# A change to a kernel

A Trainium2 kernel in raw Bass. Each change is traced through the code before it is run; then its result is given, and at the end why.

## The inputs

From the reference program:

~~~python
D_MODEL = 1024
BATCH = 1
SEQ = 256
DEPTH = 2
N_A_LAYERS = DEPTH // 2
N_B_LAYERS = DEPTH - N_A_LAYERS
CONV_WIDTH = 31
FOX_HEADS = 16
FOX_HEAD_DIM = D_MODEL // FOX_HEADS
MEM_LEN = 256
MEM_HEADS = 4
MEM_HEAD_DIM = D_MODEL // MEM_HEADS
D_FF = 4 * D_MODEL
Q_BLOCK = 128
RMS_EPS = 1e-6
LN_EPS = 1e-5
DEPTH_2 = 1
GLA_HEADS = 4
GLA_DK = D_MODEL // 16
GLA_DV = D_MODEL // 8
GLA_LOWRANK = 16
GLA_TAU = 16.0
GLA_CHUNK = 64
MOBA_HEADS = 4
MOBA_DH = 128
MOBA_BLOCK = 256
MOBA_TOPK = 3
MOBA_QCHUNK = 32
NUM_BUCKETS = 32
MAX_DISTANCE = 128
MAX_EXACT = NUM_BUCKETS // 2
D_FF_2 = 2816
FFN_RES = 0.5
EPS = 1e-6
N_MOD = 9
GLA_QK_W = GLA_HEADS * GLA_DK
GLA_V_W = GLA_HEADS * GLA_DV
MOBA_W = MOBA_HEADS * MOBA_DH
IN_SIZES = (GLA_QK_W, GLA_QK_W, GLA_V_W, GLA_LOWRANK, GLA_V_W, MOBA_W, MOBA_W, MOBA_W, D_MODEL, D_MODEL)
IN_WIDTH = sum(IN_SIZES)
_drawn_inputs = setup_inputs
def setup_inputs(seed=0):
    out = dict(first_inputs(seed))
    for name, value in second_inputs(seed + 1).items():
        if name != "x":
            out[name + "_2"] = value
    return out
def setup_inputs(seed=0):
    import zlib
    import numpy as np
    out = dict(_drawn_inputs(seed))
    spreads = {}
    factors = {'norm_mix_g': 2.958,
     'norm_mem_g': 8.0,
     'norm_memsrc_g': 8.0,
     'conv_pw1_b': 7.222,
     'conv_dw_b': 3.766,
     'conv_ln_g': 2.925,
     'conv_ln_b': 8.0,
     'kv_norm_g': 5.936,
     'b_ada_2': 6.522,
     'norm_ff1_2': 7.2,
     'norm_mix_2': 4.668,
     'b_gla_lr_2': 8.0,
     'gla_norm_2': 8.0,
     'rel_bias_2': 4.323,
     'norm_ff2_2': 7.532}
    for name, (base, spread) in spreads.items():
        noise = np.random.default_rng([zlib.crc32(name.encode()), seed]).standard_normal(out[name].shape)
        drawn = base * np.exp(spread * noise) if base else spread * noise
        out[name] = __import__('jax').numpy.asarray(drawn.astype(out[name].dtype))
    for name, factor in factors.items():
        out[name] = (out[name] * factor).astype(out[name].dtype)
    return out
~~~

## The kernel

This version passes the check below. Parts that the changes do not touch are left out, as marked.

~~~python
from contextlib import ExitStack
import numpy as np
import concourse.bass as bass
from concourse import mybir
F32 = mybir.dt.float32
F32R = mybir.dt.float32r
BF16 = mybir.dt.bfloat16
ACT = mybir.ActivationFunctionType
ALU = mybir.AluOpType
AX = mybir.AxisListType
P = 128
D = 1024
T = 256
KT = D // P
PAIRS = KT // 2
TT = T // P
# ... lines 17 to 20 left out
TAPS = 31
PAD = TAPS - 1
HEADS = 16
MEM_HEADS = 4
G_HEADS = 4
RMS_EPS = 1e-6
LN_EPS = 1e-5
RING = 4
# ... lines 29 to 31 left out
SEGMENT = KT
N_MOD = 9
HALF = D // 2
# ... lines 35 to 41 stand in the diff
    ("pw2_b", KT), ("kv", KT), ("final1", KT), ("ffa", KT), ("mixn", KT), ("ffb", KT),
    ("final2", KT), ("gla", 1), ("ada_b", N_MOD * KT), ("fgate", HEADS),
    ("rms_eps", 1), ("ln_eps", 1), ("eps_sq", 1),
# ... lines 45 to 52 left out
    def __init__(self, name, kind, chunks, elems, per_acc=1):
        self.name, self.kind, self.chunks, self.elems, self.per_acc = name, kind, chunks, elems, per_acc
        self.accs = chunks // per_acc
        self.native = name in NATIVE
def plan():
# ... lines 58 to 76 left out
    begun = {True: 0, False: 0}
# ... lines 78 to 83 left out
        if not s.native and s.name not in RESIDUALS + WHOLE + MEMORY:
# ... lines 85 to 102 left out
STAGE = {s.name: s for s in PLAN}
# ... lines 104 to 117 left out
    return 0 if name in FOLDED and p == LAST else p % 2
def fold_count(name, n):
    return 2 * FOLDED.index(name) + n
# ... lines 121 to 127 stand in the diff
ATTENTIONS = [("mem0", MEM_HEADS, MEM_HEADS), ("fox", HEADS, HEADS // 2), ("mem1", MEM_HEADS, MEM_HEADS),
              ("moba", G_HEADS, G_HEADS)]
ADA_STAGES = [("down0", range(14))] + [
# ... lines 131 to 134 left out
ADA_TILE = {slot: m for m, slot in enumerate(ADA_SLOTS)}
assert len(ADA_SLOTS) == N_MOD * KT
def elems_of(n):
    return next(s.elems for s in PLAN if not s.native and s.base <= n < s.base + s.chunks)
# ... lines 139 to 148 left out
    return sum(STAGE[n].accs for n in names[:names.index(stage)])
# ... lines 150 to 160 left out
def program(nc, dram, out):
    ctx = ExitStack()
    with ctx:
# ... lines 164 to 171 left out
        wsplit = place("wsplit", [P, RING, 2, KT * 256], F32R)
# ... lines 173 to 178 left out
        hA = place("hA", [P, KT, 2 * T], F32R)
# ... lines 180 to 196 left out
        def phased(name, shape, kb, dt=F32):
            return place(name, shape, dt, at=region + int(kb * KB))
# ... lines 199 to 201 left out
        gain_sq = place("gain_sq", [P, KT, P], at=hA_at)
        mem_h = [phased("mem_h0", [P, KT, T], 0), phased("mem_h1", [P, KT, T], 16)]
        mk0 = phased("mk0", [P, KT, T], 24)
# ... lines 205 to 210 stand in the diff
        onehot = place("onehot", [BUCKETS + 1, SKEW], at=hA_at + 12 * KB)
        onehot_r = place("onehot_r", [BUCKETS + 1, SKEW], F32R, at=hA_at + 14 * KB)
        relT = phased("relT", [BUCKETS + 1, G_HEADS], 57.96875)
# ... lines 214 to 256 left out
        acc = pb("acc", [P, 2, 2, 2 * T])
        score = pb("score", [P, 2, TT, T])
        turned = pb("turned", [P, TT, T])
        stat = pb("stat", [P, 2, T])
        skew_dram = nc.dram_tensor("skew_dram", (G_HEADS, P, SKEW), F32, kind="Internal").ap()
        spill_dram = nc.dram_tensor("spill_dram", (2, KT // 2, P, 2 * T), F32, kind="Internal").ap()
        sems = {}
        def S(name):
            if name not in sems:
                sems[name] = ctx.enter_context(nc.semaphore(name))
# ... lines 267 to 272 stand in the diff
            return mu[:] if name == "mem" else rstd[:]
        raw_loaded = [S(f"raw_loaded{i}") for i in range(RING)]
        spilled = [S(f"spilled{i}") for i in range(2)]
# ... lines 276 to 278 left out
        def groups(eng, n_chunks, body, unroll=RING, lead=0, tail=0, begun=0):
            first = lead
            last = max(first, (n_chunks - tail) // unroll * unroll)
            if last - first < 2 * unroll:
                first = last = begun
            for c in range(begun, first):
# ... lines 285 to 301 left out
        def _(sp):
            def load_x(p):
                sp.dma_start(x[:, 2 * p:2 * p + 2, :], dram["xT"][:, 2 * p:2 * p + 2, :]).then_inc(x_loaded[p], 16)
            def load_first(p):
                part = slice(2 * p * T, (2 * p + 2) * T)
                sp.dma_start(raw[:, 0, part], dram["pw1"][0, :, part]).then_inc(first_loaded[p], 16)
            def load(st, c, known):
                slot = (st.base + known) % RING
                n = st.ring + known - RING
                if n >= 0:
                    prev = next(s for s in PLAN if s.ring <= n < s.ring + s.chunks)
                    sp.wait_ge(S("native_done" if prev.native else "w_lo"), c + (st.ring - RING - prev.ring + prev.base + 1))
# ... lines 314 to 321 left out
            for c in range(1, RING):
                load(PLAN[0], c, c)
                if c == 1:
                    for tensor, name in ((taps, "taps"), (ident, "ident"), (onehot, "onehot"), (relT, "relT"),
                                         (mask_bf, "mask")):
                        sp.dma_start(tensor[:], dram[name]).then_inc(S("consts_loaded"), 16)
            sp.dma_start(mem_h[1][:], dram["memT"]).then_inc(S("mem_loaded"), 16)
# ... lines 329 to 355 left out
        def _(pe):
            def weights_ready(st, c):
                pe.wait_ge(S("w_hi"), c + (st.base + 1))
                pe.wait_ge(S("w_lo"), c + (st.base + 1))
            def acc_free(st, a, known_a):
                if st.name == "pw2" and known_a < 2:
                    pe.wait_ge(S("memory_kept"), 2 * KT - 1 + known_a)
                elif st.native and st.base + known_a >= KT + 2:
                    pe.wait_ge(S("memory_kept"), a + (st.base - KT - 1))
# ... lines 365 to 373 left out
            def native(name, h, ready=None, after=None, inside={}):
                st = STAGE[name]
                for c in range(st.chunks):
                    n = st.base + c
                    slot, par = n % RING, n % 2
                    if st.ring + c > 0:
                        pe.wait_ge(raw_loaded[slot], 16 * ((st.ring + c) // RING + 1))
                    acc_free(st, c, c)
                    for kt in range(KT):
                        if (c, kt) in inside:
                            inside[c, kt]()
                        if st.ring + c == 0 and kt % 2 == 0:
                            pe.wait_ge(first_loaded[kt // 2], 16)
                        if c == 0 and ready and kt in ready:
                            pe.wait_ge(*ready[kt])
                        for j in range(2):
                            w = raw[:, slot, kt * T:(kt + 1) * T]
                            lhs, rhs = (w[:, j * P:(j + 1) * P], h[:, kt, :])
                            if st.kind == "rows":
                                lhs, rhs = h[:, kt, j * P:(j + 1) * P], w
                            mm = nc.tensor.matmul(acc[:, par, j, 0:T], lhs, rhs, start=kt == 0, stop=kt == KT - 1)
# ... lines 395 to 408 stand in the diff
                            hi, lo = (hA[:, kt, i * T + tt * P:i * T + (tt + 1) * P] for i in range(2))
                            nc.tensor.matmul(dst, hi, w, start=kt == 0, stop=False, skip_group_check=True)
                            nc.tensor.matmul(dst, hi, lo_w, start=False, stop=False, skip_group_check=True)
                            mm = nc.tensor.matmul(dst, lo, w, start=False, stop=kt == KT - 1, skip_group_check=True)
                    mm.then_inc(S("chunk_done"), 1)
            def chunk_cols(st, slot, par, h, kts, cols_of, start, stop, ready):
                for i, kt in enumerate(kts):
# ... lines 416 to 418 left out
                    for j, at in cols_of(i):
                        mm = block_cols(acc[:, par, j, :], wsplit[:, slot, 0, at:at + P],
                                        wsplit[:, slot, 1, at:at + P], h(kt),
                                        start and i == 0, stop and i == len(kts) - 1)
                return mm
            def whole_tile(dst, w, lo_w, h, start, stop):
                nc.tensor.matmul(dst, w, h[:, 0, :], start=start, stop=False, skip_group_check=True)
                nc.tensor.matmul(dst, w, h[:, 1, :], start=False, stop=False, skip_group_check=True)
                return nc.tensor.matmul(dst, lo_w, h[:, 0, :], start=False, stop=stop, skip_group_check=True)
# ... lines 428 to 435 left out
            def open_part(name, h, c, p, ready, after=None):
# ... lines 437 to 442 left out
                for kt in (2 * p, 2 * p + 1):
                    for sem, value in ready.get(kt, []):
                        pe.wait_ge(sem, value)
                    for j in range(2):
                        at = kt * 2 * P + j * P
                        dst = open_acc(st, c)[:, j, :]
                        w, lo_w = wsplit[:, slot, 0, at:at + P], wsplit[:, slot, 1, at:at + P]
# ... lines 450 to 454 left out
                if p == PAIRS - 1:
                    mm.then_inc(S("chunk_done"), 1)
                    if after:
                        after(c)
            def linear(name, h, ready, after=None, steps=False, parts=False, begun=()):
                st = STAGE[name]
                h = h if callable(h) else tile_of(h)
                def body(c, known, half=None, pair=None, span=None):
# ... lines 463 to 523 left out
                    if ends:
                        mm.then_inc(S("chunk_done"), 1)
                        if after and (st.per_acc > 1 or known < RING or st.chunks < 3 * RING):
                            after(known)
                def part(c, p):
# ... lines 529 to 605 left out
            def residual(name, h, ready, norm, parts=(), begun=()):
# ... lines 607 to 609 left out
                def after(c):
# ... lines 611 to 723 left out
            def relative_biases(c):
                if c == 0:
                    pe.wait_ge(S("consts_loaded"), 16 * 5)
# ... lines 727 to 735 left out
            def ln_mean():
                pe.wait_ge(S("rel_copied"), G_HEADS)
                ln_sum(LN_MEAN)
            def ln_sum(folds):
                pe.wait_ge(S("ln_folded"), folds)
                for j in range(2):
                    mm = nc.tensor.matmul(stat[:, 0, :], ones[:], tsum[:, 0, j, :], start=j == 0, stop=j == 1)
# ... lines 743 to 752 stand in the diff
            residual("memo0", hM, memory_tiles(0), "ff0", begun=MEMORY_OPEN.values())
            linear("up0", hA, pair_ready(norm_base("ff0")))
            residual("down0", hid, {2 * c: [(S("up_lo"), c + 1)] for c in range(KF // 2)}, "fox")
            nb = norm_base("fox")
            def fox_chunk(name):
                ready = pair_ready(nb) if name == "k0" else pair_ready(nb + PAIRS) if name == "q0" else None
                return linear(f"fox{name}", hB if name[0] == "q" else hA, ready, steps=True)[1]
            _, fox_gates = linear("foxf", hA, None, steps=True)
# ... lines 761 to 921 left out
            def behind_mixing(stage):
                def after(c):
# ... lines 924 to 969 left out
        def _(act):
            def wait(sem, value):
                act.wait_ge(S(sem), value)
            def split_hi(st, c, known):
                n = st.base + known
                slot = n % RING
                act.wait_ge(raw_loaded[slot], (c - known) * (16 // RING) + 16 * (ring_of(n) // RING + 1))
                if n >= RING:
                    wait("chunk_done", c + (st.base - RING + 1))
                nc.scalar.activation(wsplit[:, slot, 0, 0:elems_of(n)], raw[:, slot, 0:elems_of(n)],
                                     ACT.Copy).then_inc(S("w_hi"), 1)
# ... lines 981 to 1019 left out
            def memory_out(name, dest, after=None):
                st = STAGE[name]
                for c in range(st.chunks):
                    n = st.base + c
                    wait("native_done" if st.native else "chunk_done", n + 1)
                    nc.scalar.activation(dest(c), acc[:, n % 2, :, 0:T], ACT.Copy).then_inc(S("memory_kept"), 1)
                    if after:
                        after(c)
# ... lines 1028 to 1039 left out
            def norm_hi(name, dest, which=0, shift=None, pairs=range(PAIRS)):
                nb = norm_base(name) + PAIRS * which
                for p in pairs:
# ... lines 1043 to 1048 left out
                    for j in range(2):
# ... lines 1050 to 1054 left out
                        last = nc.scalar.activation(dest[:, 2 * p + j, 0:T], tsum[:, p % 2, j, :], ACT.Identity,
                                                    bias=0.0 if shift is None else mod[:, at:at + 1])
# ... lines 1057 to 1125 left out
            def hidden_hi(name, dest):
                def post(c, known):
                    wait(f"{hidden_kind(name)}_r", c + (hidden_base(name) + 1))
                    par = (STAGE[name].acc_base + known) % 2
                    if dest is hid and name.startswith("up"):
                        out_ap = hid[:].rearrange("p (c j) t -> p c j t", j=2)[:, c, :, 0:T]
                        nc.scalar.activation(out_ap, tsum[:, par, :, :], ACT.Copy).then_inc(S(f"{hidden_kind(name)}_hi"), 1)
                    else:
                        nc.scalar.activation(dest[:, c, 0:T], tsum[:, par, 0, :],
                                             ACT.Copy).then_inc(S(f"{hidden_kind(name)}_hi"), 1)
# ... lines 1136 to 1152 left out
            def attention(name, scale, prob, probT, dest, leads=(), between={}):
# ... lines 1154 to 1157 left out
                def exps(h):
# ... lines 1159 to 1161 left out
                    for qt in range(TT):
                        at = 2 * h + qt
                        last = nc.scalar.activation(prob[:, h % 2, qt, :], score[:, h % 2, qt, :], ACT.Exp,
                                                    bias=small[:, 1, at:at + 1], scale=scale,
                                                    accum_out=small[:, 2, at:at + 1])
                    last.then_inc(S("att_exp"), 1)
                def out_hi(g):
                    wait("att_out", b + per_group * (g + 1))
                    nc.scalar.activation(dest(g * tiles, tiles), stat[:, 0:tiles, :], ACT.Copy).then_inc(S("att_hi"), 1)
# ... lines 1171 to 1176 left out
                for h in range(n_heads):
# ... lines 1178 to 1185 left out
                    nc.scalar.activation(dst, src, ACT.Copy).then_inc(S("att_turned"), 1)
# ... lines 1187 to 1196 left out
            def log_sigmoid(z, za_, zl_, sem, first):
# ... lines 1198 to 1200 left out
                nc.scalar.activation(zl_, za_, ACT.Exp, scale=-1.0).then_inc(S(sem + "_ln"), 1)
                wait(sem + "_ln", 2)
                nc.scalar.activation(za_, zl_, ACT.Ln, bias=1.0).then_inc(S(sem + "_ln"), 1)
# ... lines 1204 to 1210 left out
            nc.scalar.activation(rstd[:, 0:1], col("rms_eps"), ACT.Ln).then_inc(S("log_table"), 1)
            norm_root("mix0")
            def memory_gain(layer, kts):
                for kt in kts:
                    if layer == 0:
                        wait("mem_scaled", kt // 2 + 1)
                    else:
                        wait("mem_h", kt + 1)
                    nc.scalar.activation(mem_h[layer][:, kt, :], mem_h[1][:, kt, :], ACT.Copy,
                                         scale=col(f"src{layer}", kt)).then_inc(S("mem_h"), 1)
            def glu(c):
                wait("acc_summed", c + 1)
                nc.scalar.activation(upad[:, c, PAD:PAD + T], tsum[:, c % 2, 1, :], ACT.Sigmoid,
                                     bias=col("pw1_b", KT + c)).then_inc(S("pw1_sig"), 1)
                if c in (1, 2):
                    for into, p in ((aux[:, 0, :, :], 0), (aux[:, 1, :, :], 1)) if c == 1 else ((lowp[:], 3), (aux[:, 1, :, :], 2)):
# ... lines 1227 to 1229 left out
                        nc.scalar.activation(into, mem_h[1][:, 2 * p:2 * p + 2, :], ACT.Square).then_inc(S("norm_sq"), 1)
                elif c == 4:
                    log_table("mem")
# ... lines 1233 to 1240 stand in the diff
            last.then_inc(S("rel_spread"), 1)
            nc.scalar.activation(onehot_r[:], onehot[:], ACT.Copy).then_inc(S("rel_spread"), 1)
# ... lines 1243 to 1248 stand in the diff
                nc.scalar.activation(row, [turned, stat][c % 2][:].rearrange("p a t -> p (a t)"),
# ... lines 1250 to 1255 stand in the diff
                def after(c):
                    i = which * (KT // 2) + c
                    wait("memory_kept", KT + i + 1)
                    act.dma_start(spill_dram[which, c], spill[:, c % 2, :]).then_inc(spilled[c % 2], 16)
                    beside[which, c]()
                return after
# ... lines 1262 to 1268 left out
            def ln_squares(pairs):
                for p in pairs:
                    wait("ln_centred", p + 1)
                    if p >= 2:
                        wait("ln_folded", LN_MEAN + 1)
                    nc.scalar.activation(aux[:, p % 2, :, :], conv[:, 2 * p:2 * p + 2, :],
                                         ACT.Square).then_inc(S("ln_sq"), 1)
# ... lines 1276 to 1279 left out
            def ln_hi(p):
                wait("ln_r", p + 1)
                nc.scalar.activation(hM[:, 2 * p:2 * p + 2, 0:T], tsum[:, p % 2, :, :], ACT.Copy).then_inc(S("ln_hi"), 1)
            def ln_silu(p):
# ... lines 1284 to 1286 left out
                for j in range(2):
                    kt = 2 * p + j
                    nc.scalar.activation(aux[:, p % 2, j, :], conv[:, kt, :], ACT.Sigmoid,
                                         bias=col("ln_b", kt), scale=col("ln_g", kt))
                    last = nc.scalar.activation(tsum[:, p % 2, j, :], conv[:, kt, :], ACT.Identity,
                                                bias=col("ln_b", kt), scale=col("ln_g", kt))
                last.then_inc(S("ln_sig"), 1)
            def value_hi(c):
                split_hi(STAGE["memv1"], c, c)
            def pw2_hi(c):
                split_hi(STAGE["pw2"], c, c)
            def ln_table():
# ... lines 1299 to 1305 stand in the diff
                (1, 0): lambda: (ln_silu(3), ln_hi(2), ln_hi(3), pw2_hi(0)),
                (1, 1): lambda: pw2_hi(1),
                (1, 2): lambda: pw2_hi(2),
# ... lines 1309 to 1319 stand in the diff
                act.wait_ge(spilled[i], 16 * KT // 2)
            residual("pw2", "memq0", [hA])
            memory_attention(0, prob0, probT0, hM)
            residual("memo0", "ff0", [hA])
            feed_forward("up0")
            residual("down0", "fox", [hA])
            norm_hi("fox", hB, 1, pairs=[0, 1])
            s = STAGE["down0"]
            wait("chunk_done", s.base + s.chunks)
# ... lines 1329 to 1344 left out
            def fox_exps(h):
# ... lines 1346 to 1348 left out
                for qt in range(TT):
                    at = 2 * h + qt
                    last = nc.scalar.activation(prob1[:, h % 2, qt, :], score[:, h % 2, qt, :], ACT.Exp,
                                                bias=small[:, 1, at:at + 1], scale=1 / 8,
                                                accum_out=small[:, 2, at:at + 1])
                last.then_inc(S("att_exp"), 1)
            def fox_turned(h):
# ... lines 1356 to 1358 left out
                nc.scalar.activation(probT1[:, h % 2, :, :].rearrange("p a t -> p (a t)")[:, 0:T + P],
                                     turned[:].rearrange("p a t -> p (a t)")[:, 0:T + P],
                                     ACT.Copy).then_inc(S("att_turned"), 1)
# ... lines 1362 to 1364 left out
            for s in range(FOX_PAIRS):
# ... lines 1366 to 1375 left out
                nc.scalar.activation(fo[:, 0, s, :], stat[:, 0, :], ACT.Copy).then_inc(S("att_hi"), 1)
# ... lines 1377 to 1387 left out
            nc.scalar.activation(gain_sq[:], gain_sq[:], ACT.Identity, bias=col("rms_eps")).then_inc(S("gain_sq"), 1)
# ... lines 1389 to 1392 left out
            wait("chunk_done", s.base + s.chunks)
# ... lines 1394 to 1414 left out
            def behind_mixing(stage):
                def post(c, known):
# ... lines 1417 to 1422 left out
                    elif stage == "ingates" and c == VALUES_AT:
                        wait("gla_out", 1)
                        wait("og_silu", 1)
                        nc.scalar.activation(aux[:], score[:], ACT.Square).then_inc(S("gla_sq"), 1)
                        nc.scalar.activation(o_gla[:], score[:].rearrange("p a b t -> p (a b) t"),
                                             ACT.Copy).then_inc(S("gla_kept"), 1)
# ... lines 1429 to 1441 left out
            def gla_hi():
                wait("gla_o", 1)
                nc.scalar.activation(gl[:, :, 0:T], o_gla[:], ACT.Copy).then_inc(S("gla_hi"), 1)
# ... lines 1445 to 1462 left out
        def _(dve):
            V = nc.vector
            def wait(sem, value):
                dve.wait_ge(S(sem), value)
            AHEAD = RING - 1
            def split_lo(st, c, known):
                n = st.base + known
                slot = n % RING
                wait("w_hi", c + (st.base + 1))
                e = elems_of(n)
                V.tensor_tensor(wsplit[:, slot, 1, 0:e], raw[:, slot, 0:e], wsplit[:, slot, 0, 0:e].bitcast(F32),
                                ALU.subtract).then_inc(S("w_lo"), 1)
            def total(st, a, known_a, dest=None, width=T):
# ... lines 1476 to 1532 left out
            def add_to_x(name, gain=None, bias=None, operand=None):
                st = STAGE[name]
                n = LAST * TILEWISE.index(name) if name not in OPEN else 0
                def add(a, ka, part, scalars, op):
# ... lines 1537 to 1703 left out
            def lo_of(name, dest, pair):
                def lo(c, known):
                    wait(f"{hidden_kind(name)}_hi", c + (hidden_base(name) + 1))
                    par = (STAGE[name].acc_base + known) % 2
                    if pair:
                        d = hid[:].rearrange("p (c j) t -> p c j t", j=2)[:, c, :, :]
                        V.tensor_tensor(d[:, :, T:2 * T], tsum[:, par, :, :], d[:, :, 0:T].bitcast(F32),
                                        ALU.subtract).then_inc(S(f"{hidden_kind(name)}_lo"), 1)
                    else:
                        V.tensor_tensor(dest[:, c, T:2 * T], tsum[:, par, 0, :], dest[:, c, 0:T].bitcast(F32),
                                        ALU.subtract).then_inc(S(f"{hidden_kind(name)}_lo"), 1)
# ... lines 1715 to 1751 left out
            def attention(name, scale, prob, dest, leads=(), between={}):
# ... lines 1753 to 1756 left out
                def largest(h):
                    wait("att_scores", b + h + 1)
                    V.tensor_reduce(small[:, 0, 2 * h:2 * h + 2], score[:, h % 2, :, :], AX.X, ALU.max).then_inc(S("att_max"), 1)
# ... lines 1760 to 1769 left out
                def out_lo(g):
                    wait("att_hi", gb + g + 1)
                    V.tensor_tensor(dest(1, g * tiles, tiles), stat[:, 0:tiles, :],
                                    dest(0, g * tiles, tiles).bitcast(F32), ALU.subtract).then_inc(S("att_lo"), 1)
# ... lines 1774 to 1806 left out
            V.memset(upad[:, :, 0:PAD], 0.0).then_inc(S("pad_ready"), 1)
            wait("cols_loaded", 16)
            for p in range(PAIRS):
                dve.wait_ge(x_loaded[p], 16)
                for j in range(2):
                    kt = 2 * p + j
                    last = V.tensor_scalar(pw1_h[:, kt, :], x[:, kt, :], col("mix0", kt), None, ALU.mult)
                last.then_inc(S("pw1_h"), 1)
            for i, (into, part) in enumerate(((aux[:, 0, :, :], aux[:, 1, :, :]), (tsum[:, 0, :, :], tsum[:, 1, :, :]),
# ... lines 1816 to 1819 left out
                V.tensor_tensor(into, into, part, ALU.add).then_inc(S("input_folded"), 1)
            norm_scale("mix0")
            wait("consts_loaded", 16 * 5)
            taps_done = {kt: 0 for kt in range(KT)}
            latest = {}
# ... lines 1825 to 1831 stand in the diff
                    tap = taps_done[kt]
                    w = taps[:, tap, kt:kt + 1]
# ... lines 1834 to 1843 stand in the diff
                        ins.then_inc(S("conv_tile"), 1)
                    else:
                        ins.then_inc(S("conv_step"), 1)
                        at_step[0] += 1
                        latest[kt] = at_step[0]
            def expand(c):
                wait("native_done", c + 1)
                V.tensor_tensor(tsum[:, c % 2, :, :], acc[:, c % 2, :, 0:T], spread(rstd[:], 2),
# ... lines 1852 to 1854 left out
                u = upad[:, c, PAD:PAD + T]
                V.scalar_tensor_tensor(out=u, in0=tsum[:, c % 2, 0, :], scalar=col("pw1_b", c), in1=u,
                                       op0=ALU.add, op1=ALU.mult).then_inc(S("u_ready"), 1)
                for n in {2: (0,), 3: (1, 2)}.get(c, ()):
# ... lines 1859 to 1861 left out
                    V.tensor_tensor(aux[:, 0, :, :], aux[:, 0, :, :], lowp[:] if n == 1 else aux[:, 1, :, :],
                                    ALU.add).then_inc(S("memory_folded"), 1)
                conv_taps(BESIDE_PW1[c], c + 1)
            wait("pad_ready", 1)
            for c in range(KT):
                expand(c)
                if c == 5:
                    norm_scale("mem")
                    for p in range(PAIRS):
                        m = mem_h[1][:, 2 * p:2 * p + 2, :]
                        V.tensor_tensor(m, m, spread(mu[:], 2), ALU.mult).then_inc(S("mem_scaled"), 1)
            wait("rel_spread", 1)
            V.tensor_tensor(relrep[:, 1, :, :], relT[:].unsqueeze(2).to_broadcast([BUCKETS + 1, G_HEADS, P]),
                            relrep[:, 0, :, :].bitcast(F32), ALU.subtract).then_inc(S("rel_rest"), 1)
            conv_taps(KT * TAPS, KT)
# ... lines 1877 to 1902 stand in the diff
            wait("ln_root", 2)
            wait("ln_centred", PAIRS)
            newton("ln_rstd", 0, var[:], rstd[:], mu[:])
            def ln_lo(p):
                wait("ln_hi", p + 1)
                V.tensor_tensor(hM[:, 2 * p:2 * p + 2, T:2 * T], tsum[:, p % 2, :, :],
                                hM[:, 2 * p:2 * p + 2, 0:T].bitcast(F32), ALU.subtract).then_inc(S("ln_lo"), 1)
            def ln_product(p):
                wait("ln_sig", p + 1)
                V.tensor_tensor(tsum[:, p % 2, :, :], tsum[:, p % 2, :, :], aux[:, p % 2, :, :],
                                ALU.mult).then_inc(S("ln_r"), 1)
# ... lines 1914 to 1923 stand in the diff
            split_lo(STAGE["memv1"], 3, 3)
            ln_product(3)
            ln_lo(2)
            ln_lo(3)
            for c in range(STAGE["pw2"].chunks):
                split_lo(STAGE["pw2"], c, c)
            add_to_x("pw2", bias=lambda kt: col("pw2_b", kt), operand=("memq0", hA, lambda kt: col("memq0", kt)))
# ... lines 1931 to 1934 left out
            add_to_x("memo0", operand=("ff0", hA, lambda kt: col("ff0", kt)))
# ... lines 1936 to 1952 left out
            V.tensor_tensor(z, z, spread(col("fgate", 0, HEADS), TT), ALU.add).then_inc(S("fgate_z"), 1)
            fox_queries([2, 3])
            wait("fgate_z_ln", 3)
            V.scalar_tensor_tensor(out=small[:, 3, :], in0=small[:, 0, :], scalar=0.0, in1=small[:, 1, :],
                                   op0=ALU.min, op1=ALU.subtract).then_inc(S("logf_ready"), 1)
# ... lines 1958 to 1963 left out
            V.tensor_tensor(negc[0:HEADS, :], turned[0:HEADS, 0, :], negc_part[0:HEADS, 0, :],
                            ALU.subtract).then_inc(S("negc_rest"), 1)
# ... lines 1966 to 1968 left out
            V.tensor_tensor(negc_part[0:HEADS, 2, :], negc[0:HEADS, :], negc_part[0:HEADS, 1, :],
                            ALU.subtract).then_inc(S("negc_ready"), 1)
# ... lines 1971 to 1998 left out
            for s in range(FOX_PAIRS):
# ... lines 2000 to 2014 left out
                V.tensor_tensor(fo[:, 1, s, :], stat[:, 0, :], fo[:, 0, s, :].bitcast(F32),
                                ALU.subtract).then_inc(S("att_lo"), 1)
# ... lines 2017 to 2037 left out
            def final1_root():
                wait("out1_root", 1)
                V.tensor_scalar(aux[:, 1, 1, :], stat[:, 0, :], 1.0 / D, RMS_EPS, ALU.mult, ALU.add).then_inc(S("out1_var"), 1)
# ... lines 2041 to 2064 left out
            def behind_incols(c, known):
# ... lines 2066 to 2068 left out
                elif c == 1:
                    wait("lr_z_ln", 3)
                    V.scalar_tensor_tensor(out=loga[:], in0=loga[:], scalar=0.0, in1=za[:],
                                           op0=ALU.min, op1=ALU.subtract).then_inc(S("loga_ready"), 1)
# ... lines 2073 to 2080 left out
            def level_mask(lv):
# ... lines 2082 to 2094 left out
                V.tensor_tensor(A_same[:], A_same[:], product, ALU.add).then_inc(S("gla_masked"), 1)
# ... lines 2096 to 2101 left out
            def gla_variance(c, known):
                if c == ROOT_AT:
                    wait("gla_stat", 1)
                    wait("gla_masked", 2 * NL + 2)
                    for i in range(2):
                        V.tensor_scalar(tsum[:, i, :, :], span_banks[i][:], 1.0 / P, RMS_EPS, ALU.mult,
                                        ALU.add).then_inc(S("gla_var"), 1)
# ... lines 2109 to 2128 left out
            def gla_lo():
                wait("gla_hi", 1)
                V.tensor_tensor(gl[:, :, T:2 * T], o_gla[:], gl[:, :, 0:T].bitcast(F32), ALU.subtract).then_inc(S("gla_lo"), 1)
# ... lines 2132 to 2140 left out
            for c in range(KT):
                par = (st.acc_base + c) % 2
                t = tsum[:, par, :, :]
                wait("chunk_done", st.base + c + 1)
# ... lines 2145 to 2147 left out
                V.tensor_tensor(t, acc[:, par, :, 0:T], gates[:, c, :, :], ALU.mult).then_inc(S("acc_summed"), 1)
                wait("acc_summed", st.acc_base + c + 1)
                V.tensor_tensor(t[:, 0, :], t[:, 0, :], t[:, 1, :], ALU.add).then_inc(S("branch_r"), 1)
# ... lines 2151 to 2166 left out
            for p in range(PAIRS):
                wait("norm_sq", PAIRS * q + p + 1)
                for kt in (2 * p, 2 * p + 1):
                    last = V.tensor_scalar(x[:, kt, :], x[:, kt, :], col("final2", kt), None, ALU.mult)
# ... lines 2171 to 2175 left out
                V.tensor_tensor(pair, pair, spread(rstd[:], 2), ALU.mult).then_inc(S("final_ready"), 1)
        @block.gpsimd
        def _(pool):
# ... lines 2179 to 2184 stand in the diff
            for i in range(NL + 1):
                wait("gla_exp", i + 1)
                if i:
                    wait("gla_scores", i)
                G.tensor_tensor(qe[:], inT[:, 0:2, :], decay[:], ALU.mult).then_inc(S("gla_qk"), 1)
                G.tensor_tensor(ke[:], inT[:, 2:4, :], decay[:], ALU.mult).then_inc(S("gla_qk"), 1)
# ... lines 2191 to 2197 left out
    before = (i[:, None] <= i[None, :]).astype(np.float32)
# ... lines 2199 to 2304 left out
~~~

## The check

Each version is built for the chip and then run in the instruction-level simulator with its race detector on. The run must end, and the outputs must be finite and agree with the reference within bounds. A version can fail by a data race, a semaphore race, a deadlock, NaN or inf, wrong values, a read of memory that it has not written, or a refusal by the build. The simulator fills memory that was never written with NaN and refuses most reads of bytes that still belong to an earlier tile.

## Change 1, to the kernel above

~~~diff
--- before.py
+++ after.py
@@ -35,7 +35,7 @@
 SKEW = 512
 BUCKETS = 32
 MEMORY = ["memk0", "memv0", "memk1", "memv1"]
-NATIVE = ["pw1", "memk0", "memv0", "memk1"]
+NATIVE = ["pw1", "memk0", "memv0"]
 COLUMNS = [
     ("mix0", KT), ("mix1", KT), ("memq0", KT), ("memq1", KT), ("src0", KT), ("src1", KT),
     ("ff0", KT), ("ff1", KT), ("pw1_b", 2 * KT), ("dw_b", KT), ("ln_g", KT), ("ln_b", KT),
@@ -121,7 +121,11 @@
 def stat_count(q):
     return sum(1 if n in ("mix0", "mem") else 2 if n in FOLDED else PAIRS for n, _ in NORMS[:q])
 LN_TABLE = 3
-BESIDE_PW1 = [13, 12, 11, 11, 11, 2, 12, 0]
+BESIDE_PW1 = [13, 14, 11, 14, 11, 6, 12, 0]
+CONV_POOL = [1, 3, 5]
+CONV_STEPS = (TAPS + 1) // 2
+CONV_PRODUCTS = [0, 0, 5, 5, 4, 4, 4, 5]
+CONV_OWN = [kt for kt in range(KT) if kt not in CONV_POOL]
 LN_MEAN, LN_SQUARES = 3, 6
 BESIDE_SQUARES = {"fox": 5, "ffa": 0, "mixn": 3, "ffb": 0, "final2": 5}
 SINGLE = ["fox", "ffa", "mixn", "ffb"]
@@ -205,6 +209,8 @@
         mv0 = phased("mv0", [P, TT, D], 32)
         upad = phased("upad", [P, KT, PAD + T], 40)
         conv = phased("conv", [P, KT, T], 49)
+        conv_part = phased("conv_part", [P, 2, 2, T], 8)
+        conv_sum = phased("conv_sum", [P, 2, 2, T], 12)
         taps = phased("taps", [P, TAPS, KT], 57)
         mu = phased("mu", [P, T], 58)
         relrep = place("relrep", [BUCKETS + 1, 2, G_HEADS, P], F32R, at=hA_at + 8 * KB)
@@ -267,6 +273,9 @@
             return sems[name]
         def col(name, i=0, n=1):
             return cols[:, COL[name] + i:COL[name] + i + n]
+        def conv_acc(kt):
+            i = CONV_OWN.index(kt) % 4
+            return score[:, i // 2, i % 2, :]
         def open_acc(st, c):
             return acc[:, (st.acc_base + c // 2) % 2, c % 2, :].rearrange("p (j t) -> p j t", j=2)
         def root_of(name):
@@ -395,14 +404,27 @@
                     mm.then_inc(S("native_done"), 1)
                     if after:
                         after(c)
-            def split_values():
-                st = STAGE["memv1"]
+            def split_keys(name, inside={}):
+                st = STAGE[name]
                 for c in range(st.chunks):
                     weights_ready(st, c)
-                    pe.wait_ge(S("memory_kept"), 3 * (KT // 2) + c - 1)
+                    pe.wait_ge(S("memory_kept"), MEMORY.index(name) * (KT // 2) + c - 1)
                     for kt in range(KT):
+                        if (c, kt) in inside:
+                            inside[c, kt]()
                         if c == 0:
                             pe.wait_ge(S("mem_lo"), kt // 2 + 1)
+                        for j in range(2):
+                            w, lo_w = (wsplit[:, c, i, kt * T + j * P:kt * T + (j + 1) * P] for i in range(2))
+                            mm = whole_tile(acc[:, c % 2, j, 0:T], w, lo_w, hA[:, kt, :].rearrange("p (s t) -> p s t", s=2),
+                                            kt == 0, kt == KT - 1)
+                    mm.then_inc(S("chunk_done"), 1)
+            def split_values(name):
+                st = STAGE[name]
+                for c in range(st.chunks):
+                    weights_ready(st, c)
+                    pe.wait_ge(S("memory_kept"), MEMORY.index(name) * (KT // 2) + c - 1)
+                    for kt in range(KT):
                         w, lo_w = (wsplit[:, c, i, kt * T:(kt + 1) * T] for i in range(2))
                         for tt in range(TT):
                             dst = acc[:, c % 2, tt, 0:T]
@@ -743,10 +765,8 @@
                 mm.then_inc(S("ln_stat"), 1)
             native("memk0", mem_h[0], {kt: (S("mem_h"), kt + 1) for kt in range(KT)}, after=relative_biases)
             native("memv0", mem_h[0])
-            native("memk1", mem_h[1], {kt: (S("mem_h"), KT + kt + 1) for kt in range(KT)},
-                   after=None,
-                   inside={(1, 5): ln_mean, (2, 6): lambda: ln_sum(LN_SQUARES)})
-            split_values()
+            split_keys("memk1", {(0, 1): ln_mean, (1, 5): lambda: ln_sum(LN_SQUARES)})
+            split_values("memv1")
             residual("pw2", hM, {2 * p: [(S("ln_lo"), p + 1)] for p in range(PAIRS)}, "memq0")
             memory_attention(0, hA, mq0, mk0, lambda kt, at, n: mv0[:, kt, at:at + n], prob0, probT0,
                              (S("memory_kept"), 2 * KT), hM)
@@ -1233,8 +1253,34 @@
                     norm_root("mem")
                 elif c == 5:
                     memory_gain(0, range(KT))
+            conv_steps = [(i, kt, n) for i, kt in enumerate(CONV_POOL) for n in range(CONV_STEPS)]
+            made = [0]
+            def conv_products(count):
+                for i, kt, n in conv_steps[made[0]:made[0] + count]:
+                    if n == 0:
+                        wait("u_ready", kt + 1)
+                        if i >= 2:
+                            wait("conv_pool", i - 1)
+                        dest = conv_sum[:, i % 2, :, :]
+                    else:
+                        m = i * (CONV_STEPS - 1) + n - 1
+                        if m >= 2:
+                            wait("conv_used", m - 1)
+                        dest = conv_part[:, m % 2, :, :]
+                    for tap in range(2 * n, min(2 * n + 2, TAPS)):
+                        u, w = upad[:, kt, tap:tap + T], taps[:, tap, kt:kt + 1]
+                        if tap == 0:
+                            last = nc.scalar.activation(dest[:, 0, :], u, ACT.Identity, bias=col("dw_b", kt), scale=w)
+                        else:
+                            last = nc.scalar.activation(dest[:, tap % 2, :], u, ACT.Copy, scale=w)
+                    last.then_inc(S("conv_made"), 1)
+                made[0] += count
+            wait("pad_ready", 1)
             for c in range(KT):
                 glu(c)
+                if c == 2:
+                    wait("consts_loaded", 16 * 5)
+                conv_products(CONV_PRODUCTS[c])
             wait("consts_loaded", 16 * 5)
             for h in range(G_HEADS):
                 last = nc.scalar.activation(relrep[:, 0, h, :], relT[:, h:h + 1].to_broadcast([BUCKETS + 1, P]), ACT.Copy)
@@ -1243,6 +1289,7 @@
             wait("cond_loaded", 16)
             nc.scalar.activation(ada_w[:].rearrange("p a d -> p (a d)"), cact[:], ACT.Sigmoid).then_inc(S("cond_sig"), 1)
             nc.scalar.activation(ident_bf[:], ident[:], ACT.Copy).then_inc(S("ident_bf"), 1)
+            conv_products(5)
             def copy_biases(c):
                 row = rel_rows[:, c, :]
                 wait("rel_made", c + 1)
@@ -1250,6 +1297,7 @@
                                      ACT.Copy, scale=float(P) ** 0.5).then_inc(S("rel_copied"), 1)
                 wait("rel_copied", c + 1)
                 act.dma_start(skew_dram[c], row).then_inc(S("skew_stored"), 16)
+                conv_products(4)
                 if c == 3:
                     memory_gain(1, range(KT))
             def spill_out(which):
@@ -1299,7 +1347,7 @@
                 nc.scalar.preload_act_table_set("natural_log_exp_and_others")
                 nc.scalar.activation(rstd[:, 0:1], col("ln_eps"), ACT.Ln).then_inc(S("log_table"), 1)
             beside = {
-                (0, 0): lambda: (ln_table(), ln_squares(range(PAIRS)), value_hi(0)),
+                (0, 0): lambda: value_hi(0),
                 (0, 1): lambda: (ln_root(), value_hi(1)),
                 (0, 2): lambda: (ln_silu(0), ln_silu(1), ln_hi(0), value_hi(2)),
                 (0, 3): lambda: (ln_silu(2), ln_hi(1), value_hi(3)),
@@ -1309,11 +1357,20 @@
                 (1, 3): lambda: pw2_hi(3),
             }
             memory_out("memk0", lambda c: mk0[:, 2 * c:2 * c + 2, :], copy_biases)
-            memory_out("memv0", lambda c: mv0[:, :, c * T:(c + 1) * T])
-            wait("skew_stored", 16 * G_HEADS)
-            for p in range(PAIRS):
-                nc.scalar.activation(hA[:, 2 * p:2 * p + 2, 0:T], mem_h[1][:, 2 * p:2 * p + 2, :],
-                                     ACT.Copy).then_inc(S("mem_hi"), 1)
+            def memory_operand():
+                wait("skew_stored", 16 * G_HEADS)
+                for p in range(PAIRS):
+                    wait("mem_h", KT + 2 * p + 2)
+                    nc.scalar.activation(hA[:, 2 * p:2 * p + 2, 0:T], mem_h[1][:, 2 * p:2 * p + 2, :],
+                                         ACT.Copy).then_inc(S("mem_hi"), 1)
+            def key_hi(c):
+                if c == 0:
+                    memory_operand()
+                if c == 3:
+                    ln_table()
+                    ln_squares(range(PAIRS))
+                split_hi(STAGE["memk1"], c, c)
+            memory_out("memv0", lambda c: mv0[:, :, c * T:(c + 1) * T], key_hi)
             memory_out("memk1", spill_at(0), spill_out(0))
             memory_out("memv1", spill_at(1), spill_out(1))
             for i in range(2):
@@ -1825,7 +1882,7 @@
             at_step = [0]
             def conv_taps(n, made):
                 for i in range(n):
-                    begun = [kt for kt in range(made) if taps_done[kt] < TAPS][:2]
+                    begun = [kt for kt in CONV_OWN if kt < made and taps_done[kt] < TAPS][:2]
                     if not begun:
                         return
                     kt = begun[i % len(begun)]
@@ -1834,10 +1891,13 @@
                     u = upad[:, kt, tap:tap + T]
                     if tap == 0:
                         wait("u_ready", kt + 1)
-                        ins = V.tensor_scalar(conv[:, kt, :], u, w, col("dw_b", kt), ALU.mult, ALU.add)
+                        if CONV_OWN.index(kt) >= 4:
+                            wait("conv_tile", CONV_OWN.index(kt) - 3)
+                        ins = V.tensor_scalar(conv_acc(kt), u, w, col("dw_b", kt), ALU.mult, ALU.add)
                     else:
                         wait("conv_step", latest[kt])
-                        ins = V.scalar_tensor_tensor(out=conv[:, kt, :], in0=u, scalar=w, in1=conv[:, kt, :],
+                        out_ap = conv[:, kt, :] if tap == TAPS - 1 else conv_acc(kt)
+                        ins = V.scalar_tensor_tensor(out=out_ap, in0=u, scalar=w, in1=conv_acc(kt),
                                                      op0=ALU.mult, op1=ALU.add)
                     taps_done[kt] = tap + 1
                     if tap == TAPS - 1:
@@ -1877,26 +1937,30 @@
             def ln_fold(into, first, second, done):
                 V.tensor_tensor(tsum[:, into, :, :], first, second, ALU.add).then_inc(S("ln_folded"), 1)
                 wait("ln_folded", done)
-            wait("conv_tile", KT)
+            wait("conv_tile", len(CONV_OWN))
+            wait("conv_pool", len(CONV_POOL))
             ln_fold(0, conv[:, 0:2, :], conv[:, 2:4, :], 1)
             ln_fold(1, conv[:, 4:6, :], conv[:, 6:8, :], 2)
             ln_fold(0, tsum[:, 0, :, :], tsum[:, 1, :, :], LN_MEAN)
+            for p in range(PAIRS):
+                wait("mem_hi", p + 1)
+                V.tensor_tensor(hA[:, 2 * p:2 * p + 2, T:2 * T], mem_h[1][:, 2 * p:2 * p + 2, :],
+                                hA[:, 2 * p:2 * p + 2, 0:T].bitcast(F32), ALU.subtract).then_inc(S("mem_lo"), 1)
+            split_lo(STAGE["memk1"], 0, 0)
+            split_lo(STAGE["memk1"], 1, 1)
             wait("ln_stat", 1)
             V.tensor_scalar(mu[:], stat[:, 0, :], 1.0 / D, None, ALU.mult).then_inc(S("ln_mean"), 1)
             wait("ln_mean", 1)
             for p in range(PAIRS):
                 c2 = conv[:, 2 * p:2 * p + 2, :]
                 V.tensor_tensor(c2, c2, spread(mu[:], 2), ALU.subtract).then_inc(S("ln_centred"), 1)
-            for p in range(PAIRS):
-                wait("mem_hi", p + 1)
-                V.tensor_tensor(hA[:, 2 * p:2 * p + 2, T:2 * T], mem_h[1][:, 2 * p:2 * p + 2, :],
-                                hA[:, 2 * p:2 * p + 2, 0:T].bitcast(F32), ALU.subtract).then_inc(S("mem_lo"), 1)
+            split_lo(STAGE["memk1"], 2, 2)
             wait("ln_sq", 2)
             ln_fold(0, aux[:, 0, :, :], aux[:, 1, :, :], LN_MEAN + 1)
             wait("ln_sq", PAIRS)
             ln_fold(1, aux[:, 0, :, :], aux[:, 1, :, :], LN_MEAN + 2)
             ln_fold(0, tsum[:, 0, :, :], tsum[:, 1, :, :], LN_SQUARES)
-            split_lo(STAGE["memv1"], 0, 0)
+            split_lo(STAGE["memk1"], 3, 3)
             wait("ln_root", 1)
             V.tensor_scalar(var[:], stat[:, 0, :], 1.0 / D, LN_EPS, ALU.mult, ALU.add).then_inc(S("ln_var"), 1)
             wait("ln_var", 1)
@@ -1914,10 +1978,11 @@
             for p in range(PAIRS):
                 c2 = conv[:, 2 * p:2 * p + 2, :]
                 V.tensor_tensor(c2, c2, spread(rstd[:], 2), ALU.mult).then_inc(S("ln_y"), 1)
-            split_lo(STAGE["memv1"], 1, 1)
+            split_lo(STAGE["memv1"], 0, 0)
             ln_product(0)
             ln_product(1)
             ln_lo(0)
+            split_lo(STAGE["memv1"], 1, 1)
             split_lo(STAGE["memv1"], 2, 2)
             ln_product(2)
             ln_lo(1)
@@ -2179,6 +2244,19 @@
             G = nc.gpsimd
             def wait(sem, value):
                 pool.wait_ge(S(sem), value)
+            for i, kt in enumerate(CONV_POOL):
+                total = conv_sum[:, i % 2, :, :]
+                for n in range(1, CONV_STEPS):
+                    m = i * (CONV_STEPS - 1) + n - 1
+                    wait("conv_made", i * CONV_STEPS + n + 1)
+                    if n > 1:
+                        wait("conv_used", m)
+                    into, part = total, conv_part[:, m % 2, :, :]
+                    if n == CONV_STEPS - 1:
+                        into, part = total[:, 0, :], part[:, 0, :]
+                    G.tensor_tensor(into, into, part, ALU.add).then_inc(S("conv_used"), 1)
+                wait("conv_used", (i + 1) * (CONV_STEPS - 1))
+                G.tensor_tensor(conv[:, kt, :], total[:, 0, :], total[:, 1, :], ALU.add).then_inc(S("conv_pool"), 1)
             wait("norm_lo", norm_base("fox") + PAIRS)
             G.memset(negc_row[:], 0.0).then_inc(S("negc_zeroed"), 1)
             wait("acc_summed", STAGE["incols"].acc_base + 3)
~~~

### Trace

1. Hunks in order.
- `NATIVE` loses `memk1`.
- `BESIDE_PW1` changes and the `CONV_*` constants appear.
- `conv_part` goes at region 8 KB and `conv_sum` at 12 KB.
- `conv_acc` maps tiles onto `score`.
- PE gets `split_keys` and `split_values(name)`, and `ln_mean`/`ln_sum` move to chunks 0 and 1.
- ACT gets `conv_products` (semaphores `conv_made`, `conv_used`, `conv_pool`, `u_ready`) and a `pad_ready` wait.
- ACT gets `memory_operand` and `key_hi`; `ln_table` and `ln_squares` move ahead.
- DVE taps run over `CONV_OWN` in PSUM, and the mean, `mem_lo` and `split_lo` steps are reordered.
- Pool gets the add loop.

2. Space. Each new tile is 2·2·256·4 = 4 KiB, so they fill 8–12 and 12–16 KB of the region. Printed neighbours: `mem_h0` 0–8, `mem_h1` 16–24, `mk0` 24, `mv0` 32, `upad` 40 to 48.94, `conv` 49–57. None of them touches 8–16. Does a hidden tile, such as `rel_rows` or `pw1_h`, sit there? Their lines are left out. The `skew_stored` wait just before `hA` is written hints that `rel_rows` lies in `hA`, but this is not proved.

3. Products count. `CONV_STEPS` = 16, so 48 steps. `CONV_PRODUCTS` sums to 27, then 5, then 4·4 = 16: 48. All are issued. Step n=15 has only tap 30, into `dest[:, 0, :]`, and Pool takes `part[:, 0, :]` there. The unwritten half is never read.

4. Product inputs. Tile 1 starts after `glu(2)` with `u_ready` 2, given by `expand(1)`. Tile 3 starts at step 16, inside c=5 (14 made before it), with `u_ready` 4. Tile 5 starts in `copy_biases(0)` with `u_ready` 6. None waits on an expand that needs a later glu. Pad columns are covered by `wait("pad_ready", 1)`, and `taps` by `consts_loaded` 80 at c=2. A `[P,1]` scale or bias is a legal ACT operand.

5. Double buffer. ACT writing part m waits `conv_used` ≥ m-1, meaning additions 0..m-2 are done; addition m-2 read slot m%2. For m=2 that is 1; for m=44 it is 43. Pool waits `conv_made` ≥ 16i+n+1: for i=0, n=1 that is 2, covering both the sum and the part; for i=2, n=15 it is 48. The earlier add into `total` is closed by `wait("conv_used", m)` when n>1. At n=1 the sum comes from ACT. `conv_sum[0]` is reused at i=2 behind `conv_pool` 1. The final add waits 15, 30, 45. Each semaphore has one incrementing engine. All Pool operands are in SBUF, as required.

6. Own taps. `CONV_OWN` = 0,2,4,6,7 and `score` holds four 1 KiB slots in two banks. Tile 7 reuses slot 0. Could `conv_tile` 1 come from another tile? c=0 gives 13 taps of tile 0, c=1 gives at least 14 more, and tile 2 starts only at c=2, so tile 0 reaches 31 first. The first increment is therefore tile 0, and `wait("conv_tile", 1)` orders the reuse. Each step waits `conv_step` of its predecessor. One input is PSUM and the output is fp32, which the Trainium skill allows VectorE. No printed access to `score` falls in this phase; attention comes after LN.

7. PSUM in `split_keys`. Each `acc[:, c % 2, j]` is one 2 KiB bank, with `start` on the first matmul only. c=0 waits `memory_kept` 7, which is `memv0` chunk 2 (4+3), the last user of parity 0. c=1 waits 8; c=2 waits 9, `memk1` chunk 0. `split_values` starts at 11, `memk1` chunk 2 (8+3). `memory_out` uses `chunk_done` n+1 with n=0..3 and then 4..7, which matches if `memk1` gets base 0, as `wsplit[:, c]` assumes; the plan loop is left out, but it follows order and `native`.

8. Weight slots. `memk1` would be ring 16–19 and `memv1` 20–23. `split_hi` for n=0 waits `raw_loaded` 16·5. `memv1` chunk c waits `chunk_done` c+1, and its load waits `w_lo` c+1. `pw2` becomes n=8+c and waits `chunk_done` c+5, already met in `beside[1, c]`.

9. `hA` overwrite. `memory_operand` runs after `memv0` chunk 0 is kept. `relrep` and `onehot_r` were last read by PE for the fourth bias, and `rel_made` 4 was waited in `copy_biases(3)`; `skew_stored` 64 follows. `mem_h[1]` is final through `wait("mem_h", KT + 2 * p + 2)`, and DVE reads it behind `mem_hi`.

10. Deadlock on the new order? ACT: kept 5, `mem_hi` ×4, `w_hi` 1; kept 6, `w_hi` 2; kept 7, `w_hi` 3; kept 8, then `ln_squares` waits `ln_centred`. DVE: three folds, four `mem_lo`, `split_lo` 0 and 1, then `ln_stat` 1. PE chunk 0 has `w_lo` 1 and kept 7, and at (0,1) needs `rel_copied` 4 and `ln_folded` 3: all present. DVE centres and splits 2 (`w_hi` 3 present). ACT squares 0 and 1, DVE makes fold 4, ACT squares 2 and 3, DVE makes folds 5 and 6, and ACT gives `w_hi` 4. PE at (1,5) needs `ln_folded` 6, made without anything beyond `ln_stat` 1. No cycle.

11. Continuing: ACT (0,1) runs `ln_root` after `chunk_done` 2, and the second `ln_sum` lies inside chunk 1. The body of `ln_root` is left out. DVE then splits `memv1` 0 and does products 0 and 1 (ACT (0,2), `chunk_done` 3; `w_lo` 3 present), then `ln_lo(0)`, split 1, split 2 (`w_hi` 7 after `ln_hi(0)`). ACT (0,3) needs `chunk_done` 4, with `w_lo` 4 present. It closes.

12. Shared scratch. `tsum[0]` is rewritten by fold 4 after `ln_stat` 1. `stat` is rewritten after `mu` was read, since fold 6 follows `wait("ln_mean", 1)`. `ln_table` writes `rstd[:, 0:1]`; the last `expand` read was closed by `acc_summed` 8 in `glu(7)`. `aux[0]` is rewritten for p=2 behind `ln_folded` 4. `ln_fold` reads Pool's tiles behind `conv_pool` 3.

13. DVE waiting on `conv_pool` 3 needs ACT through `copy_biases(3)`, which needs PE's biases, which need `rel_rest`, issued before the long `conv_taps`. Pool has no other wait in front. No cycle there.

14. Weighing: no fault stands. The riskiest new access is the overwrite of `conv_part` beside Pool, closed by `wait("conv_used", m - 1)`. What remains is the hidden placement at 8–16 KB and the hidden plan counts. The forecast is a pass.

Verdict before the run: it passes the check (chance of passing: 82 in 100).

### Result

The version passed the check. It also gave the right result on a Trainium2 chip.

## Why change 1 passed

A near version failed with a data race:

~~~text
RaceCondition: Single-core race (core 0)
READ(mem_h1_73) without proper synchronization with prior op WRITE(mem_h1_73) which is Activation instruction #144, but this READ is only synchronized with Activation instructions through #140.
Prior Instruction I-9760 : ACT Activation wait:S[mem_h]>=1 out=[dt.float32@mem_h1_73_set:[[2048, 128], [1, 256]]] in=[dt.float32@mem_h1_73_set:[[2048, 128], [1, 256]], 0, dt.float32@cols_59_set+40:[[252, 128], [1, 1]], 0] func=ActivationFunctionType.Copy  update:S[mem_h]++1
[cut]
~~~

From that version to this one:

~~~diff
--- before.py
+++ after.py
@@ -1361,4 +1361,5 @@
                 wait("skew_stored", 16 * G_HEADS)
                 for p in range(PAIRS):
+                    wait("mem_h", KT + 2 * p + 2)
                     nc.scalar.activation(hA[:, 2 * p:2 * p + 2, 0:T], mem_h[1][:, 2 * p:2 * p + 2, :],
                                          ACT.Copy).then_inc(S("mem_hi"), 1)
~~~

The riskiest place is `memory_operand`, where ACT copies `mem_h[1]` into `hA`. ACT itself rewrote those tiles in place in `memory_gain(1, range(KT))`, with `mem_h` counts 9 to 16. `wait("mem_h", KT + 2 * p + 2)` asks for 10, 12, 14 and 16, so both tiles of each pair have landed.

The near version lacks only this wait. The message's writer, #144, waits `S[mem_h]>=1`, which fits `memory_gain(1, ...)` at kt 0. The unnamed reader is likely the first copy in `memory_operand`. The limit #140 fits too. The last product step (m=44) waits `conv_used` 43, meaning part 42 is made and used. After that part come two activations for m=43 and one for m=44, then #144.

The message, which does not print the reader, and the one-line repair together give the rule: a read on ACT must be synchronized with ACT's own earlier write. The Trainium skill agrees for a ScalarE accumulator output used as the next op's scale, which it measured stale without a semaphore.

The old kernel copied without that wait, but only after all of `memv0`. Its last PE chunk waited `memory_kept` 6, which comes from an ACT copy after `memory_gain(1, ...)`, and ACT then waited `native_done` 16. Here the copy follows `memv0` chunk 0, whose PE wait is only `memory_kept` 3.

The trace in hindsight. The forecast was right. Step 9 decided it: it quotes `wait("mem_h", KT + 2 * p + 2)`, the line the near version lacks, though it does not say that writer and reader are both ACT. Step 14 ranked `conv_part` as riskiest; no near run tests that wait.

Steps 2, 7 and 11 rested on left-out placement, plan and `ln_root` lines, as did step 12 on where `expand` increments `acc_summed`. The pass settles the doubt about 8 to 16 KB and the stage bases for this build.

To carry over. When a copy is moved earlier on an engine, check whether the waits it used to follow were what ordered it after that same engine's own write of its source, and look for an explicit wait at the new place.
